# A change to a kernel

A Trainium2 kernel in Tile. Each change is traced through the code before it is run; then its result is given, and at the end why.

## The inputs

From the reference program:

~~~python
D_MODEL = 1024
BATCH = 1
SEQ = 512
DEPTH = 2
DEC_BATCH = 8
DEC_SEQ = 8
PAST_LEN = 4096
PAGE_SIZE = 128
N_EVEN = (DEPTH + 1) // 2
N_ODD = DEPTH // 2
H_A = 4
DK_A = 128
DV_A = 128
W_A = H_A * DV_A
H_B = 4
W_B = D_MODEL // 2
BLK_B = W_B // H_B
LRU_C = 8.0
CONV_W = 4
D_INNER_C = 2 * D_MODEL
P_C = 64
H_C = D_INNER_C // P_C
N_C = 128
G_C = 4
HPG_C = H_C // G_C
CONV_DIM_C = D_INNER_C + 2 * G_C * N_C
IN_C = D_INNER_C + CONV_DIM_C + H_C
IN_EVEN = 2 * H_A * DK_A + 2 * W_A + 2 * W_B
D_FF = -(-8 * D_MODEL // (3 * 256)) * 256
PLE_DIM = 256
CHUNK = 64
EPS = 1e-6
F32 = jnp.float32
kernel_name = 'hgrn2_rglru_mamba2_hybrid_step'
~~~

The reference program's inputs, by name, type and shape:

~~~text
x_prompt: float32 [1, 512, 1024]
x_sample: float32 [8, 8, 1024]
state_hgrn: float32 [1, 8, 4, 128, 128]
state_lru_h: float32 [1, 8, 512]
state_lru_conv: float32 [1, 8, 3, 512]
state_ssm: float32 [1, 8, 32, 64, 128]
state_ssm_conv: float32 [1, 8, 3, 3072]
p_prompt: float32 [2, 1, 512, 256]
p_sample: float32 [2, 8, 8, 256]
g_mix: float32 [2, 1024]
g_ffn: float32 [2, 1024]
g_ple: float32 [2, 1024]
g_final: float32 [1024]
w_even_in: float32 [1, 1024, 3072]
hgrn_lb: float32 [1, 512]
hgrn_gnorm: float32 [1, 512]
lru_conv_w: float32 [1, 4, 512]
lru_conv_b: float32 [1, 512]
lru_wa: float32 [1, 4, 128, 128]
lru_ba: float32 [1, 4, 128]
lru_wx: float32 [1, 4, 128, 128]
lru_bx: float32 [1, 4, 128]
lru_lam: float32 [1, 512]
w_even_out: float32 [1, 1024, 1024]
ssm_in: float32 [1, 1024, 5152]
ssm_conv_w: float32 [1, 4, 3072]
ssm_conv_b: float32 [1, 3072]
ssm_dt_bias: float32 [1, 32]
ssm_a_log: float32 [1, 32]
ssm_d: float32 [1, 32]
ssm_gnorm: float32 [1, 2048]
ssm_out: float32 [1, 2048, 1024]
ffn_w1: float32 [2, 1024, 2816]
ffn_w3: float32 [2, 1024, 2816]
ffn_w2: float32 [2, 2816, 1024]
ple_up: float32 [2, 256, 1024]
ple_gate: float32 [2, 1024, 1024]
~~~

## The kernel

This version passes the check below. Parts that the changes do not touch are left out, as marked.

~~~python
import math
from contextlib import ExitStack
import numpy as np
import concourse.bacc as _bacc
import concourse.bass as bass
import concourse.tile as tile
from concourse import mybir
from concourse._compat import with_exitstack
from concourse.bass_utils import run_bass_kernel_spmd
F = mybir.dt.float32
R = mybir.dt.float32r
I32 = mybir.dt.int32
U8 = mybir.dt.uint8
AF = mybir.ActivationFunctionType
OP = mybir.AluOpType
P = 128
D = 1024
KD = D // P
SEQ = 512
NB = 8
LB = 8
T = SEQ + NB * LB
HF = T // 2
NCH = SEQ // P
EPS = 1e-6
DFF = 2816
NF = DFF // P
CW = 4
LRU_C = 8.0
NH = 4
TP = (CW - 1) + SEQ + NB * (CW - 1 + LB)
TC = TP - (CW - 1)
SB0 = SEQ + CW - 1
SBW = CW - 1 + LB
NG = 4
RAW, WPRE = 2, 3
UPB, UB, YB, EB, ECB, LOOK = 1, 7, 12, 1, 1, 2
OUT_AT = {4: [(0, range(0, 4))], 5: [(0, range(4, 8))], 8: [(1, range(0, 4))], 9: [(1, range(4, 8))],
          12: [(2, range(0, 3))], 13: [(2, range(3, 5))], 14: [(2, range(5, 7))], 15: [(2, range(7, 8)), (3, range(8))]}
GT = [[4 * g, 4 * g + 1, 4 * g + 2, 4 * g + 3, 16 + g, 20 + g] for g in range(NG)]
LEVELS = (64, 32, 16, 8, 4, 2, 1)
def param_table():
    names = [("g_mix", 2 * KD), ("g_ffn", 2 * KD), ("g_ple", 2 * KD), ("g_final", KD), ("lb", 4), ("gnorm", 4),
             ("lcw", 16), ("lcb", 4), ("lba", 4), ("lbx", 4), ("lam", 4), ("scw", 96), ("scb", 24), ("sgn", 16),
             ("sd", 16), ("dtb", 1), ("alog", 1), ("lh0", 4 * NB)]
    off, at = {}, 0
    for n, w in names:
        off[n] = at
        at += w
    return off, at
PAR, NPAR = param_table()
def const_table():
    names = [("ident", P), ("ones", P), ("smask", T), ("tri", P), ("tri8", 64), ("blk", NB), ("vblk", NB), ("sel", 32), ("psel", 64)]
    off, at = {}, 0
    for n, w in names:
        off[n] = at
        at += w
    return off, at
CST, NCST = const_table()
@with_exitstack
def trunk(ctx, tc, a, stop=None):
    nc = tc.nc
    V, S, G, PE = nc.vector, nc.scalar, nc.gpsimd, nc.tensor
    cp = ctx.enter_context(tc.tile_pool(name="const", bufs=1))
    wp = ctx.enter_context(tc.tile_pool(name="weights", bufs=2))
    ac = ctx.enter_context(tc.tile_pool(name="acts", bufs=16))
    tp = ctx.enter_context(tc.tile_pool(name="tmp", bufs=2))
    pm = ctx.enter_context(tc.tile_pool(name="pmm", bufs=2, space=bass.MemoryType.PSUM))
    pq = ctx.enter_context(tc.tile_pool(name="psc", bufs=2, space=bass.MemoryType.PSUM))
    cst = cp.tile([P, NCST], F, name="cst")
    par = cp.tile([P, NPAR], F, name="par")
    x = [cp.tile([P, T], F, name=f"x{k}") for k in range(KD)]
# ... lines 73 to 77 left out
    def c_(name, w, rows=P):
        return cst[:rows, CST[name]:CST[name] + w]
# ... lines 80 to 82 left out
    def pcol(name, i=0, n=1):
        return par[:, PAR[name] + i:PAR[name] + i + n]
    def v2(t):
        return t.rearrange("p (a b) -> p a b", a=2)
    def seqs(t, w):
        return t[:, SEQ:].rearrange("p (b w) -> p b w", w=w)
    def smp_in(up):
        return up[:, SB0:].rearrange("p (b w) -> p b w", w=SBW)
    def smp_out(u):
        return smp_in(u)[:, :, :LB]
    def pad_evac(up, ps, r, buf):
        smp = smp_in(up)
        G.memset(up[:, :3], 0.0)
        G.tensor_copy(smp[:, :, :3], buf.rearrange("p (b w) -> p b w", w=3))
        V.tensor_tensor(up[:, 3:3 + HF], ps[:, 0, :], r[:, :HF], op=OP.mult)
        V.tensor_tensor(up[:, 3 + HF:3 + SEQ], ps[:, 1, :SEQ - HF], r[:, HF:SEQ], op=OP.mult)
        V.tensor_tensor(smp[:, :, 3:], ps[:, 1, SEQ - HF:].rearrange("p (b w) -> p b w", w=LB), seqs(r, LB), op=OP.mult)
    def conv_state(up, out):
        G.tensor_copy(out[:, :3], up[:, SEQ:SEQ + 3])
        G.tensor_copy(out[:, 3:].rearrange("p (b w) -> p b w", w=3), smp_in(up)[:, :, SBW - 3:])
    def tmp(tag, bufs=2, w=T, dt=F):
        return tp.tile([P, w], dt, tag=tag, name=tag, bufs=bufs)
    def bank(name="s", tag="s"):
        return pq.tile([P, 512], F, tag=tag, name=name)
    def split(src, pool, tag, scale=None, n=T, bufs=None):
        hi = pool.tile([P, n], R, tag=tag + "h", name=tag + "h", bufs=bufs)
        lo = pool.tile([P, n], R, tag=tag + "l", name=tag + "l", bufs=bufs)
        if scale is None:
            S.activation(hi, src, AF.Copy)
            V.tensor_tensor(lo, src, hi.bitcast(F), op=OP.subtract)
        else:
            S.activation(hi, src, AF.Copy, scale=scale)
            V.scalar_tensor_tensor(lo, src, scale, hi.bitcast(F), op0=OP.mult, op1=OP.subtract)
        return hi, lo
    def wraw(ap, kt):
        raw = wp.tile([P, 1024], F, tag="raw", name="wraw", bufs=RAW)[:, :kt * P]
        nc.sync.dma_start(raw, ap)
        return raw
    def wsplit(raw, kt, pool, bufs):
        hi = pool.tile([P, 1024], R, tag="whi", name="whi", bufs=bufs)[:, :kt * P]
        lo = pool.tile([P, 1024], R, tag="wlo", name="wlo", bufs=bufs)[:, :kt * P]
        S.activation(hi, raw, AF.Copy)
        V.tensor_tensor(lo, raw, hi.bitcast(F), op=OP.subtract)
        return hi, lo
    def wload(ap, kt):
        return wsplit(wraw(ap, kt), kt, wp, 2)
    def mm_half(ps, wts, acts, s, last_first=False):
        n = len(acts)
        for j, k in enumerate(reversed(range(n)) if last_first else range(n)):
            m = acts[k]
            wh, wl = wts[k // 8]
            cols = slice((k % 8) * P, (k % 8 + 1) * P)
            h, l = (t[s] if isinstance(t, tuple) else t[:, s * HF:(s + 1) * HF] for t in m)
            for i, (w, v) in enumerate(((wh, h), (wh, l), (wl, h))):
                PE.matmul(ps, w[:, cols], v, start=(j == 0 and i == 0), stop=(j == n - 1 and i == 2))
    def wtiles(ap, n):
        return [wload(ap[:, k * P:min(k + 8, n) * P], min(8, n - k)) for k in range(0, n, 8)]
    def gemm(ap, acts, by_half=True, last_first=False):
        ps = pm.tile([P, 2, 512], F, tag="mm", name="mm")
        n = len(acts)
        if not by_half:
            for k0 in range(0, n, 6):
                kt = min(6, n - k0)
                wh, wl = wload(ap[:, k0 * P:(k0 + kt) * P], kt)
                for j in range(kt):
                    k = k0 + j
                    h, l = acts[k]
                    for i, (w, m) in enumerate(((wh, h), (wh, l), (wl, h))):
                        for s in range(2):
                            PE.matmul(ps[:, s, :HF], w[:, j * P:(j + 1) * P], m[:, half(s)],
                                      start=(k == 0 and i == 0), stop=(k == n - 1 and i == 2))
            return ps[:, :, :HF]
        wts = wtiles(ap, n)
        for s in range(2):
            mm_half(ps[:, s, :HF], wts, acts, s, last_first)
        return ps[:, :, :HF]
    def chunk(c):
        return slice(c * P, (c + 1) * P) if c < NCH else slice(SEQ, T)
    def rnorm(accs, n, lo, hi, outs):
        w = hi - lo
        nch = -(-w // P)
        last = w - (nch - 1) * P
        ps = bank("ssq")
# ... lines 166 to 169 left out
        ms = tp.tile([P, nch], F, tag="ms", name="ms")
        y = tp.tile([P, nch], F, tag="ry", name="ry")
        t = tp.tile([P, nch], F, tag="rt", name="rt")
        V.tensor_scalar(ms, ps[:, :nch], 1.0 / n, EPS, op0=OP.mult, op1=OP.add)
        V.tensor_scalar(t.bitcast(I32), ms.bitcast(I32), 1, None, op0=OP.logical_shift_right)
        V.tensor_scalar(y.bitcast(I32), t.bitcast(I32), -1.0, float(0x5F3759DF), op0=OP.mult, op1=OP.add)
        for _ in range(3):
            V.scalar_tensor_tensor(t, y, -0.5, y, op0=OP.mult, op1=OP.mult)
            V.tensor_tensor(t, t, ms, op=OP.mult)
            V.scalar_tensor_tensor(y, t, 1.5, y, op0=OP.add, op1=OP.mult)
        dg = tmp("t1", 2)
        f = nch - 1
        V.tensor_tensor(dg[:, :f * P].rearrange("p (c m) -> p c m", m=P), ident[:, None, :].to_broadcast([P, f, P]),
                        y[:, :f, None].to_broadcast([P, f, P]), op=OP.mult)
        V.tensor_scalar(dg[:, f * P:w], ident[:, P - last:], y[:, f:], None, op0=OP.mult)
        for b0 in range(0, w, 512):
            b1 = min(w, b0 + 512)
            pb = bank("rbc")
            for c0 in range(b0, b1, P):
                c1 = min(w, c0 + P)
                PE.matmul(pb[:, c0 - b0:c1 - b0], ones, dg[:, c0:c1], start=True, stop=True)
            for out, sc in outs:
                S.activation(out[:, lo + b0:lo + b1], pb[:, :b1 - b0], AF.Copy, scale=sc)
    def half(s):
        return slice(s * HF, (s + 1) * HF)
    class XIn:
        def __init__(self, gname=None, gi=0, norm=True):
            self.gname, self.gi, self.norm = gname, gi, norm
            self.parts = [[[None, None], [None, None]] for _ in range(KD)]
            self.r = None
        def cut(self, s, k):
            scale = None if self.gname is None else pcol(self.gname, self.gi + k)
            hi, lo = split(x[k][:, half(s)], ac, "xa", scale=scale, n=HF)
            self.parts[k][0][s], self.parts[k][1][s] = hi, lo
        def half(self, s):
            if self.norm:
                if self.r is None:
                    self.r = tmp("rb", 2)
                acc = tp.tile([P, HF], F, tag="ach", name="ach", bufs=1)
            for k in range(KD):
                self.cut(s, k)
                if self.norm:
                    square_add(acc, x[k][:, half(s)], k == 0)
                if k % 4 == 3:
                    yield
            if self.norm:
                rnorm([acc], D, s * HF, (s + 1) * HF, [(self.r, 1.0)])
        def whole(self):
            self.r = tmp("rb", 2)
            acc = tmp("acc", 1)
            for k in range(KD):
                square_add(acc, x[k], k == 0)
                self.cut(0, k)
            rnorm([acc], D, 0, T, [(self.r, 1.0)])
            for k in range(KD):
                self.cut(1, k)
            return self
        def both(self):
            for s in range(2):
                run(self.half(s))
            return self
        @property
        def acts(self):
            return [(tuple(h), tuple(l)) for h, l in self.parts]
    def run(gen):
        for _ in gen:
            pass
    def square_add(acc, src, first):
        if first:
            S.activation(acc, src, AF.Square)
        else:
            sq = tmp("t2", 2)[:, :src.shape[-1]]
            S.activation(sq, src, AF.Square)
            V.tensor_tensor(acc, acc, sq, op=OP.add)
    def out_proj(w, acts, r=None, by_half=True, last_first=True, ms=range(KD)):
        for m in ms:
            ps = gemm(w[m], acts, by_half, last_first)
            for s in range(2):
                xh, src = x[m][:, half(s)], ps[:, s]
                if r is not None:
                    t = tmp("t1", 2)[:, :HF]
                    V.tensor_tensor(t, src, r[:, half(s)], op=OP.mult)
                    G.tensor_tensor(xh, xh, t, op=OP.add)
                else:
                    V.tensor_tensor(xh, src, xh, op=OP.add)
    def wcols(w, k0, n):
        return [w[m][:, k0 * P:(k0 + n) * P] for m in range(KD)]
    def transpose_chunks(src, dst):
        ps = bank("tr")
        for c in range(NCH):
            PE.transpose(ps[:, chunk(c)], src[:, chunk(c)], ident)
        S.activation(dst[:, :NCH, :], ps.rearrange("p (c m) -> p c m", c=NCH), AF.Copy)
        ps = bank("trs")
        PE.transpose(ps[:64, :P], src[:, SEQ:T], ident)
        S.activation(dst[:64, NCH, :], ps[:64, :P], AF.Copy)
    def even_mixer():
        xin = XIn("g_mix", 0).both()
        acts, r = xin.acts, xin.r
        w_in, w_out = a["w_ein"], a["w_eout"]
        with ExitStack() as es:
            hp = es.enter_context(tc.tile_pool(name="even", bufs=2))
            msk = hp.tile([P, 8, P], U8, tag="msk", name="msk", bufs=1)
            raw = wp.tile([P, 1024], F, tag="raw", name="mraw", bufs=RAW)
            nc.sync.dma_start(raw, a["msk"])
            V.tensor_copy(msk.rearrange("p a b -> p (a b)"), raw)
            lbt = hp.tile([P, 16], F, tag="lbt", name="lbt", bufs=1)
# ... lines 276 to 285 left out
            gn4 = hp.tile([P, NH], F, tag="gn4", name="gn4", bufs=1)
            V.tensor_scalar(gn4, pcol("gnorm", 0, NH), 0.25, None, op0=OP.mult)
            def lru_consts():
                n = 4
                t = hp.tile([P, 40], F, tag="lruc", name="lruc", bufs=1)
# ... lines 291 to 311 left out
            lcv = hp.tile([P, NH, NB * 3], F, tag="lcv", name="lcv", bufs=1)
            nc.sync.dma_start(lcv, a["lc0"])
            lco = hp.tile([P, NH, 27], F, tag="lco", name="lco", bufs=1)
            lho = hp.tile([P, NH, 9], F, tag="lho", name="lho", bufs=1)
            lw = hp.tile([P, 8, P], F, tag="lw", name="lw", bufs=1)
            nc.sync.dma_start(lw, a["w_lru"])
            def lru(i):
                ub = gemm(w_in[20 + i], acts)
                up = hp.tile([P, TP], F, tag="up", name="up", bufs=1)
                pad_evac(up, ub, r, lcv[:, i, :])
                conv_state(up, lco[:, i, :])
                ut = hp.tile([P, TP], F, tag="lu", name="lu", bufs=1)
# ... lines 324 to 328 left out
                def gate(wi, bias):
                    ps = pm.tile([P, 2, 512], F, tag="mm", name="gate")
                    for s in range(2):
                        PE.matmul(ps[:, s, :TC // 2], lw[:, wi, :], u[:, s * (TC // 2):(s + 1) * (TC // 2)],
                                  start=True, stop=True)
                    th = hp.tile([P, TC], F, tag="lt", name="lt", bufs=3)
                    S.activation(v2(th), ps[:, :, :TC // 2], AF.Tanh, bias=bias, scale=0.5)
                    return th
# ... lines 337 to 340 left out
                av = hp.tile([P, TC], F, tag="lt", name="la", bufs=3)
# ... lines 342 to 348 left out
                st = hp.tile([P, 9], F, tag="lst", name="lst", bufs=1)
# ... lines 350 to 360 left out
                yg = hp.tile([P, T], F, tag="yo", name="yo", bufs=8)
# ... lines 362 to 366 left out
            def head(h):
                fz = gemm(w_in[4 + h], acts)
                z = hp.tile([P, T], F, tag="hz", name="hz", bufs=3)
                V.tensor_tensor(v2(z), fz, v2(r), op=OP.mult)
                t1 = hp.tile([P, T], F, tag="ht", name="ht", bufs=2)
                t2 = hp.tile([P, T], F, tag="ht", name="ht2", bufs=2)
# ... lines 373 to 383 left out
                b = hp.tile([P, T], F, tag="hb", name="hb", bufs=3)
# ... lines 385 to 387 left out
                q = hp.tile([P, T], F, tag="hq", name="hq", bufs=3)
# ... lines 389 to 396 left out
                vt = hp.tile([P, 5, P], F, tag="vt", name="vt", bufs=2)
                transpose_chunks(v, vt)
                yield
                am = hp.tile([P, SEQ + 64], F, tag="am", name="am", bufs=2)
                G.memset(am, 0.0)
                def scores(lhs, rhs, li, sample):
                    ps = bank("lev")
                    for c in range(NCH):
                        PE.matmul(ps[:, chunk(c)], lhs[:, chunk(c)], rhs[:, chunk(c)], start=True, stop=True)
                    V.copy_predicated(am[:, :SEQ].rearrange("p (c m) -> p c m", c=NCH),
                                      msk[:, li:li + 1, :].to_broadcast([P, NCH, P]),
                                      ps.rearrange("p (c m) -> p c m", c=NCH))
                    if sample:
                        ps = bank("levs")
                        PE.matmul(ps[:64, :64], lhs[:, SEQ:T], rhs[:, SEQ:T], start=True, stop=True)
                        V.copy_predicated(am[:64, SEQ:], msk[:64, li, :64], ps[:64, :64])
                scores(k, q, 7, True)
                yield
                for li, m in enumerate(LEVELS):
                    w = T if m <= 4 else SEQ
                    nb = w // (2 * m)
                    def lv(t_):
                        return t_[:, :w].rearrange("p (n h m) -> p n h m", h=2, m=m)
                    d = hp.tile([P, T], F, tag="hd", name="hd", bufs=2)
                    mt = hp.tile([P, T], F, tag="hm", name="hm", bufs=2)
# ... lines 422 to 436 left out
                g = hp.tile([P, T], F, tag="yo", name="yo", bufs=8)
# ... lines 438 to 441 left out
                eb = hp.tile([P, T], F, tag="heb", name="heb", bufs=2)
                S.activation(eb, b, AF.Exp)
                G.tensor_tensor(q, q, eb, op=OP.mult)
                d = hp.tile([P, T], F, tag="hd", name="hdk", bufs=2)
# ... lines 446 to 451 left out
                kt = hp.tile([P, 5, P], F, tag="kt", name="kt", bufs=1)
# ... lines 453 to 456 left out
                for c in range(NCH):
# ... lines 458 to 462 left out
                    ns = hp.tile([P, P], F, tag="st", name="st", bufs=2)
# ... lines 464 to 470 left out
                s0 = hp.tile([P, NB, P], F, tag="s0", name="s0", bufs=2)
# ... lines 472 to 477 left out
                vb = hp.tile([64, NB, P], F, tag="vb", name="vb", bufs=1)
# ... lines 479 to 493 left out
                o = hp.tile([P, T], F, tag="ho", name="ho", bufs=1)
# ... lines 495 to 505 left out
            def split_out(os):
                parts = [[split(o[:, half(s)], ac, "xa", n=HF) for s in range(2)] for o in os]
                return [tuple(zip(*p)) for p in parts]
            def proj_b():
                acts_b = split_out(ob)
                for m in range(KD):
                    out_proj(wcols(w_out, 4, 4), acts_b, ms=[m])
                    yield
            for _ in range(3):
                next(heads[0])
            for k in range(NH + 1):
                lev = heads[k] if k < NH else iter(())
                tail = heads[k - 1] if k else iter(())
                fill = [t_ for t_ in (heads[k + 1:k + 2] + lrus[k:k + 1])]
                if k == NH:
                    nc.sync.dma_start(a["lco"], lco)
                    nc.sync.dma_start(a["lho"], lho)
                    fill = [proj_b()]
                todo = [0] * 8 if len(fill) == 1 else [1, 0, 1, 0, 1, 0, 1]
                for i in range(8):
                    if k < NH:
                        next(lev)
                    next(tail, None)
                    if todo:
                        next(fill[todo.pop(0)], None)
            out_proj(wcols(w_out, 0, 4), split_out(oa))
    def odd_mixer(xin):
        acts, r = xin.acts, xin.r
        w_in, w_out = a["w_sin"], a["w_sout"]
        with ExitStack() as es:
            hp = es.enter_context(tc.tile_pool(name="odd", bufs=2))
            kp = hp.tile([P, 137], F, tag="kp", name="kp", bufs=1)
# ... lines 538 to 543 left out
            cpads = [hp.tile([P, 2, 4, 32], F, tag=f"cpad{i}", name="cpad", bufs=1) for i in range(2)]
            for t_ in cpads:
                G.memset(t_, 0.0)
            sel = hp.tile([P, 32], R, tag="sel", name="sel", bufs=1)
            S.activation(sel, c_("sel", 32), AF.Copy)
            pd = gemm(a["w_dt"], acts)
            dt = hp.tile([P, T], F, tag="u", name="dt", bufs=UB)
            V.tensor_tensor(v2(dt), pd, v2(r), op=OP.mult)
            e = tmp("t1", 2)
            u = tmp("t1", 2)
            l = tmp("t2", 2)
            S.activation(e, dt, AF.Abs, bias=pcol("dtb"))
            S.activation(e, e, AF.Exp, scale=-1.0)
            V.tensor_scalar(u, e, 1.0, None, op0=OP.add)
            S.activation(l, u, AF.Ln)
            V.scalar_tensor_tensor(u, u, -1.0, e, op0=OP.add, op1=OP.subtract)
            V.tensor_tensor(l, l, u, op=OP.subtract)
            V.tensor_scalar(dt, dt, pcol("dtb"), 0.0, op0=OP.add, op1=OP.max)
            V.tensor_tensor(dt, dt, l, op=OP.add)
            la = tmp("t2", 2)
            V.tensor_scalar(la, dt, aneg, None, op0=OP.mult)
            cum = hp.tile([P, T], F, tag="u", name="cum", bufs=UB)
            V.tensor_tensor_scan(cum, smask, la, 0.0, op0=OP.mult, op1=OP.add)
            chl = hp.tile([P, T], R, tag="chl", name="chl", bufs=1)
            S.activation(chl, cum, AF.Copy)
            V.tensor_tensor(chl[32:64, :], cum[32:64, :], chl[32:64, :].bitcast(F), op=OP.subtract)
            wd = tmp("t2", 2)
            cp3, wp3 = (t_[:32, :SEQ].rearrange("p (c m) -> p c m", m=P) for t_ in (cum, wd))
            V.tensor_tensor(wp3, cp3[:, :, P - 1:P].to_broadcast([32, NCH, P]), cp3, op=OP.subtract)
            cs3, ws3 = (t_[:32, SEQ:].rearrange("p (c m) -> p c m", m=LB) for t_ in (cum, wd))
            V.tensor_tensor(ws3, cs3[:, :, LB - 1:LB].to_broadcast([32, NB, LB]), cs3, op=OP.subtract)
            S.activation(wd[:32, :], wd[:32, :], AF.Exp)
            tm = hp.tile([P, 3, 5, 32], F, tag="tm", name="tm", bufs=1)
            for i, (src, sc) in enumerate(((dt, 1.0), (cum, 1.0), (wd, 1.0))):
                ps = bank("tmp")
                for c in range(5):
                    cc = chunk(c)
                    n = cc.stop - cc.start
                    PE.transpose(ps[:n, c * 32:(c + 1) * 32], src[:32, cc], ident[:32, :32])
                S.activation(tm[:, i, :NCH, :], ps[:, :P].rearrange("p (c h) -> p c h", h=32), AF.Copy, scale=sc)
                S.activation(tm[:64, i, NCH, :], ps[:64, P:P + 32], AF.Copy, scale=sc)
            dtT, cuT, wT = tm[:, 0], tm[:, 1], tm[:, 2]
            pe_ = hp.tile([P, 2 * P], F, tag="dupb", name="ecp", bufs=1)[:32, :P]
            G.memset(pe_, 0.0)
            G.tensor_copy(pe_.rearrange("p (i w) -> p i w", w=32)[:, :, :16],
                          cum[:32, SEQ:].rearrange("p (i w) -> p i w", w=16))
            S.activation(pe_, pe_, AF.Exp)
            ps = bank("ect")
            PE.transpose(ps[:, :32], pe_, ident[:32, :32])
            ecT = hp.tile([P, 32], F, tag="ecT", name="ecT", bufs=1)
            S.activation(ecT, ps[:, :32], AF.Copy)
            ps = bank("el")
            for c in range(12):
                o = c * P + P - 1 if c < NCH else SEQ + (c - NCH) * LB + LB - 1
                PE.matmul(ps[:, c * 32:(c + 1) * 32], chl[:, o:o + 1].to_broadcast([P, P]), sel, start=True, stop=True)
            el = hp.tile([P, 12, 32], F, tag="el", name="el", bufs=1)
            S.activation(el, ps[:, :384].rearrange("p (c h) -> p c h", h=32), AF.Exp)
            def dup(src, rows=P, f=None, tag="dup"):
                n = 2 if f is None else 1
                tok = src[:rows, SEQ:] if f is None else src[:rows, SEQ + 32 * f:SEQ + 32 * f + 32]
                d = hp.tile([P, n * P], F, tag=tag, name="dup", bufs=1)
                V.tensor_copy(d[:rows].rearrange("p (f d t) -> p f d t", f=n, d=4),
                              tok.rearrange("p (f t) -> p f t", f=n)[:, :, None, :].to_broadcast([rows, n, 4, 32]))
                return d
            dws = hp.tile([P, 2, 32], F, tag="dws", name="dws", bufs=1)
            V.tensor_tensor(wd[:32, SEQ:], dt[:32, SEQ:], wd[:32, SEQ:], op=OP.mult)
            pd = dup(wd, 32, tag="dupb")
            ps = bank("dws")
            for f in range(2):
                PE.transpose(ps[:, f * 32:(f + 1) * 32], pd[:32, f * P:(f + 1) * P], ident[:32, :32])
            S.activation(dws, ps[:, :64].rearrange("p (f h) -> p f h", f=2), AF.Copy)
            def tile_of(tag, bufs, w=T, dt=F):
                return hp.tile([P, w], dt, tag=tag, name=tag, bufs=bufs)
            def unit_tile(dt=F):
                return hp.tile([P, T], dt, tag="u", name="u", bufs=UB)
            def box(tag, bufs, a_, w=P, dt=F):
                return hp.tile([P, a_, w], dt, tag=tag, name=tag, bufs=bufs)
            def conv_tile(i, out, scv, sco):
                ps = gemm(w_in[16 + i], acts)
                up = tile_of("up", UPB, TP)
                pad_evac(up, ps, r, scv)
                conv_state(up, sco)
                u = tile_of("cu", 1, TP)
                uc = u[:, :TC]
                V.tensor_scalar(uc, up[:, :TC], cw[:, i:i + 1], cb_[:, i:i + 1], op0=OP.mult, op1=OP.add)
                for k in range(1, CW):
                    V.scalar_tensor_tensor(uc, up[:, k:k + TC], cw[:, 24 * k + i:24 * k + i + 1], uc, op0=OP.mult, op1=OP.add)
                S.activation(up[:, :TC], uc, AF.Tanh)
                V.scalar_tensor_tensor(out[:, :SEQ], up[:, :SEQ], 1.0, u[:, :SEQ], op0=OP.add, op1=OP.mult)
                V.scalar_tensor_tensor(seqs(out, LB), smp_out(up), 1.0, smp_out(u), op0=OP.add, op1=OP.mult)
            class Group:
                pass
            def bc_conv(g):
                q = Group()
                q.g, q.ya = g, []
                q.scv = hp.tile([P, 6, 24], F, tag="scv", name="scv", bufs=2)
                nc.sync.dma_start(q.scv, a["sc0"][g])
                q.sco = hp.tile([P, 6, 27], F, tag="sco", name="sco", bufs=2)
                q.B = tile_of("bf", 1)
                conv_tile(16 + g, q.B, q.scv[:, 4, :], q.sco[:, 4, :])
                q.C = tile_of("cf", 2)
                conv_tile(20 + g, q.C, q.scv[:, 5, :], q.sco[:, 5, :])
                return q
            def prelude(q):
                g, Bf, Cf = q.g, q.B, q.C
                q.bt = box("bt", 1, NCH)
                ps = bank("tr")
                for c in range(NCH):
                    PE.transpose(ps[:, chunk(c)], Bf[:, chunk(c)], ident)
                S.activation(q.bt, ps.rearrange("p (c m) -> p c m", c=NCH), AF.Copy)
                q.gm = tile_of("gm", 1)
                ps = bank("g")
                for c in range(NCH):
                    PE.matmul(ps[:, chunk(c)], Bf[:, chunk(c)], Cf[:, chunk(c)], start=True, stop=True)
                V.tensor_tensor(q.gm[:, :SEQ].rearrange("p (c m) -> p c m", m=P), ps.rearrange("p (c m) -> p c m", m=P),
                                c_("tri", P)[:, None, :].to_broadcast([P, NCH, P]), op=OP.mult)
                ps = bank("gs")
                PE.matmul(ps[:64, :64], Bf[:, SEQ:], Cf[:, SEQ:], start=True, stop=True)
                V.tensor_tensor(q.gm[:64, SEQ:], ps[:64, :64], c_("tri8", 64, 64), op=OP.mult)
                q.cpad = cpads[g % 2]
                for j in range(2):
                    src = Cf[:, SEQ:].rearrange("p (i j l) -> p j i l", j=2, l=LB)[:, j]
                    G.tensor_copy(q.cpad[:, j, :, j * LB:(j + 1) * LB], src)
                bq = dup(Bf, tag="dupb")
                q.bm = hp.tile([P, 2, 4, P], R, tag="bm", name="bm", bufs=1)
                ps = bank("bts")
                for f in range(2):
                    PE.transpose(ps[:, f * P:(f + 1) * P], bq[:, f * P:(f + 1) * P], ident)
                br = tile_of("br", 1, 2 * P, R)
                S.activation(br, ps[:, :2 * P], AF.Copy)
                V.tensor_tensor(br[64:96], ps[64:96, :2 * P], br[64:96].bitcast(F), op=OP.subtract)
                for f in range(2):
                    G.tensor_tensor(q.bm[:, f], br.bitcast(F)[:, None, f * P:(f + 1) * P].to_broadcast([P, 4, P]),
                                    c_("blk", 4)[:, :, None].to_broadcast([P, 4, P]), op=OP.mult)
            def x_conv(q, m):
                xs = unit_tile()
                conv_tile(4 * q.g + m, xs, q.scv[:, m, :], q.sco[:, m, :])
                if m == 3:
                    nc.sync.dma_start(a["sco"][q.g], q.sco)
                return xs
            def z_gate(q, m):
                pz = gemm(w_in[4 * q.g + m], acts)
                zt = unit_tile()
                V.tensor_tensor(v2(zt), pz, v2(r), op=OP.mult)
                th = tmp("t1", 2)
                S.activation(th, zt, AF.Tanh, scale=0.5)
                V.scalar_tensor_tensor(zt, th, 1.0, zt, op0=OP.add, op1=OP.mult)
                return zt
            def scan(q, m, xs, sz):
                h0 = q.g * 8 + 2 * m
                hs = slice(h0, h0 + 2)
                u = 4 * q.g + m
                def chd(t_):
                    return t_.rearrange("p c (h q) -> p c h q", q=64)
                def hb(t3, c, rows=P):
                    n = c.stop - c.start
                    return t3[:rows, c, hs][:, :, :, None].to_broadcast([rows, n, 2, 64])
                s0 = box("s0", 2, NB)
                nc.sync.dma_start(s0, a["ss0"][u])
                pt = bank("xt").rearrange("p (c m) -> p c m", m=P)
                for c in range(NCH):
                    PE.transpose(pt[:, c, :], xs[:, chunk(c)], ident)
                xd = box("xd", 2, 5)
                V.tensor_tensor(chd(xd[:, :NCH]), chd(pt), hb(dtT, slice(0, NCH)), op=OP.mult)
                xh = box("xh", 1, NCH)
                G.tensor_tensor(chd(xh), chd(xd[:, :NCH]), hb(wT, slice(0, NCH)), op=OP.mult)
                pt = bank("xts").rearrange("p (c m) -> p c m", m=P)
                PE.transpose(pt[:64, 0, :], xs[:, SEQ:], ident)
                dx = dup(xs)
                for f in range(2):
                    PE.transpose(pt[:, 1 + f, :], dx[:, f * P:(f + 1) * P], ident)
                V.tensor_tensor(chd(xd[:64, NCH:]), chd(pt[:64, :1]), hb(dtT, slice(NCH, NCH + 1), 64), op=OP.mult)
                xf = box("xf", 1, 2)
                V.tensor_tensor(chd(xf), chd(pt[:, 1:3]), hb(dws, slice(0, 2)), op=OP.mult)
                xr = box("xr", 2, 2, P, R)
                S.activation(xr, xf, AF.Copy)
                V.tensor_tensor(xr[32:64], xf[32:64], xr[32:64].bitcast(F), op=OP.subtract)
                pd = bank("ds").rearrange("p (c m) -> p c m", m=P)
                for c in range(NCH):
# ... lines 723 to 725 left out
                for c in range(1, NCH):
                    for j in range(2):
                        o = slice(64 * j, 64 * j + 64)
                        V.scalar_tensor_tensor(st[:, c, o], st[:, c - 1, o], el[:, c, h0 + j:h0 + j + 1], pd[:, c, o],
                                               op0=OP.mult, op1=OP.add)
                nc.sync.dma_start(a["ssp"][:, h0 * 64:(h0 + 2) * 64], st[:, NCH - 1, :])
                yield
                yi = bank("yi")
                for b in range(NB):
# ... lines 735 to 737 left out
                V.tensor_tensor(chd(ys), chd(yi[:, None, :P]), ecT[:, None, hs][:, :, :, None].to_broadcast([P, 1, 2, 64]),
                                op=OP.mult)
                G.tensor_tensor(chd(s0), chd(s0), hb(el, slice(NCH, NCH + NB)), op=OP.mult)
                for f in range(2):
                    ps = bank("us").rearrange("p (j m) -> p j m", m=P)
                    for j in range(4):
                        PE.matmul(ps[:, j, :], q.bm[:, f, j, :], xr[:, f, :], start=True, stop=True)
                    V.tensor_tensor(s0[:, 4 * f:4 * f + 4], s0[:, 4 * f:4 * f + 4], ps, op=OP.add)
                nc.sync.dma_start(a["sss"][u], s0)
                es = hp.tile([64, 2, 64], F, tag="es", name="es", bufs=2)
                ps = bank("cbs")
                for j in range(2):
                    PE.matmul(ps[:64, j * 64:(j + 1) * 64], sel[:, h0 + j:h0 + j + 1].to_broadcast([P, 64]), chl[:, SEQ:],
                              start=True, stop=True)
                for j in range(2):
                    S.activation(es[:, j, :], ps[:64, j * 64:(j + 1) * 64], AF.Relu, bias=cuT[:64, NCH, h0 + j:h0 + j + 1],
# ... lines 754 to 756 left out
                E = box("E", EB, 2, SEQ)
                Ec = box("Ec", ECB, 2, SEQ - P)
                for j in range(2):
                    h = h0 + j
                    cb = bank("cb")
                    PE.matmul(cb, sel[:, h:h + 1].to_broadcast([P, P]), chl[:, :SEQ], start=True, stop=True)
                    for c in range(NCH):
                        S.activation(E[:, j, chunk(c)], cb[:, chunk(c)], AF.Relu, bias=cuT[:, c, h:h + 1], scale=-1.0)
                    S.activation(Ec[:, j, :], cb[:, P:], AF.Exp)
                S.activation(E, E, AF.Exp, scale=-1.0)
                V.tensor_tensor(E, E, q.gm[:, None, :SEQ].to_broadcast([P, 2, SEQ]), op=OP.mult)
                G.tensor_tensor(Ec, Ec, q.C[:, None, P:SEQ].to_broadcast([P, 2, SEQ - P]), op=OP.mult)
                rows = [slice(64 * j, 64 * j + 64) for j in range(2)]
                yq = bank("yq", "o")
                PE.matmul(yq[:, :64], ys[:, 0, :], c_("psel", 64), start=True, stop=False)
                for j in range(2):
                    PE.matmul(yq[rows[j], :64], xd[:64, NCH, rows[j]], es[:, j, :], start=False, stop=True)
                yp = bank("yp", "o")
                for c in range(NCH):
                    for j in range(2):
                        PE.matmul(yp[rows[j], chunk(c)], xd[:, c, rows[j]], E[:, j, chunk(c)], start=True, stop=(c == 0))
                    for j in range(2 if c else 0):
                        PE.matmul(yp[rows[j], chunk(c)], st[:, c - 1, rows[j]], Ec[:, j, chunk(c - 1)], start=False, stop=True)
                sd = pcol("sd", u)
                y = xs
                V.scalar_tensor_tensor(y[:, :SEQ], y[:, :SEQ], sd, yp, op0=OP.mult, op1=OP.add)
                V.scalar_tensor_tensor(y[:, SEQ:], y[:, SEQ:], sd, yq[:, :64], op0=OP.mult, op1=OP.add)
                G.tensor_tensor(y, y, sz, op=OP.mult)
                scale = sgh[:, u:u + 1]
                last = q.g == NG - 1
                if last:
                    q.ya.append(tuple(zip(*[split(y[:, half(s)], ac, "xa", scale=scale, n=HF) for s in range(2)])))
                else:
                    hi, lo = (hp.tile([P, T], R, tag="ya", name="ya", bufs=YB) for _ in range(2))
                    S.activation(hi, y, AF.Copy, scale=scale)
                    q.ya.append((hi, lo))
                if m == 0:
                    q.acc = tmp("acc", 1)
                    S.activation(q.acc, y, AF.Square)
                else:
                    sq = tmp("t2", 2)
                    S.activation(sq, y, AF.Square)
                    V.tensor_tensor(q.acc, q.acc, sq, op=OP.add)
                if not last:
                    V.scalar_tensor_tensor(lo, y, scale, hi.bitcast(F), op0=OP.mult, op1=OP.subtract)
            def group_norm(q):
                q.rg = tmp("rb", 2)
                rnorm([q.acc], 4 * 512, 0, T, [(q.rg, 1.0)])
            def group_out(q, ms):
                out_proj(wcols(w_out, 4 * q.g, 4), q.ya, q.rg, ms=ms)
            groups, xs, zs = {}, {}, {}
            units = 4 * NG
            def feed(u):
                if u < units and u not in xs:
                    if u % 4 == 0:
                        groups[u // 4] = bc_conv(u // 4)
                    xs[u] = x_conv(groups[u // 4], u % 4)
            def gate(u):
                if u < units:
                    zs[u] = z_gate(groups[u // 4], u % 4)
            for u in range(LOOK):
                feed(u)
            prelude(groups[0])
            gate(0)
            for u in range(units):
                q = groups[u // 4]
                if u % 4 == 0 and u:
                    prelude(q)
                sc = scan(q, u % 4, xs[u], zs[u])
                next(sc)
                if u % 4 == 0 and u:
                    group_norm(groups[u // 4 - 1])
                for _ in sc:
                    pass
                if u == units - 1:
                    group_norm(q)
                feed(u + LOOK)
                gate(u + 1)
                for g_, ms in OUT_AT.get(u, []):
                    group_out(groups[g_], ms)
    def ffn(i):
        xin = XIn("g_ffn", i * KD).whole()
        acts, r = xin.acts, xin.r
        w1, w3, w2 = a["w1"][i], a["w3"][i], a["w2"][i]
        with tc.tile_pool(name=f"ffn{i}", bufs=11) as hp:
            for part in range(2):
                hs = []
                for f in range(part * 11, part * 11 + 11):
                    p1 = gemm(w1[f], acts)
                    u = tmp("t1", 2)
                    V.tensor_tensor(v2(u), p1, v2(r), op=OP.mult)
                    s = tmp("t2", 2)
                    S.activation(s, u, AF.Silu)
                    p3 = gemm(w3[f], acts)
                    V.tensor_tensor(s, s, r, op=OP.mult)
                    V.tensor_tensor(v2(s), p3, v2(s), op=OP.mult)
                    hs.append(split(s, hp, "h"))
                out_proj(wcols(w2, part * 11, 11), hs, by_half=False)
    def ple_up(i, hp):
        pa = []
        for k in range(2):
            pt = tmp("t1", 2)
            nc.sync.dma_start(pt, a["pT"][i][:, k, :])
            pa.append(split(pt, hp, "pa", bufs=2))
        ev = [[hp.tile([P, 2, HF], F, tag="ev", name="ev", bufs=8) for _ in range(KD // 2)] for _ in range(2)]
        for m in range(KD):
            pe = gemm(a["wup"][i][m], pa)
            for s in range(2):
                S.activation(ev[s][m // 2][:, m % 2, :], pe[:, s], AF.Copy, scale=0.5)
        return ev
    def ple(i, ha, ev, after):
        with tc.tile_pool(name=f"pleb{i}", bufs=KD - WPRE) as hb:
            acts = XIn(norm=False).both().acts
            wts = []
            for m in range(KD):
                raw = wraw(a["wg"][i][m], KD)
                wts.append([wsplit(raw, KD, *((ha, WPRE) if m < WPRE else (hb, KD - WPRE)))])
            def chain(s, acc):
                r = tmp("rb", 2)
                rnorm([acc[:, :HF], acc[:, HF:]], D, s * HF, (s + 1) * HF, [(r, 1.0)])
                yield
                for m in range(KD):
                    v = ev[s][m // 2][:, m % 2, :]
                    eng = G if m % 2 else V
                    eng.tensor_tensor(v, v, r[:, half(s)], op=OP.mult)
                    xs_ = x[m][:, half(s)]
                    V.scalar_tensor_tensor(xs_, v, pcol("g_ple", i * KD + m), xs_, op0=OP.mult, op1=OP.add)
                yield from after(s)
            prev = iter(())
            for s in range(2):
                acc = tmp("acc", 1)
                for j in range(KD // 2):
                    pg = pm.tile([P, 2, 512], F, tag="mm", name="mmg")
                    for q in range(2):
                        mm_half(pg[:, q, :HF], wts[2 * j + q], acts, s)
                    th = tmp("t2", 2)
                    v = ev[s][j]
                    S.activation(v2(th), pg[:, :, :HF], AF.Tanh, scale=0.5)
                    V.scalar_tensor_tensor(v, v2(th), 1.0, v, op0=OP.add, op1=OP.mult)
                    square_add(acc, v.rearrange("p a b -> p (a b)"), j == 0)
                    next(prev, None)
                run(prev)
                prev = chain(s, acc)
            run(prev)
    def final(s):
        acc = tp.tile([P, HF], F, tag="ach", name="ach", bufs=1)
        for k in range(KD):
            square_add(acc, x[k][:, half(s)], k == 0)
        yield
        r = tmp("rb", 2)
        rnorm([acc], D, s * HF, (s + 1) * HF, [(r, 1.0)])
        yield
        for k in range(KD):
            xs_ = x[k][:, half(s)]
            V.scalar_tensor_tensor(xs_, xs_, pcol("g_final", k), r[:, half(s)], op0=OP.mult, op1=OP.mult)
            nc.sync.dma_start(a["yT"][:, k, half(s)], xs_)
    def dump():
        for k in range(KD):
            nc.sync.dma_start(a["yT"][:, k, :], x[k])
    mid = XIn("g_mix", KD)
    for i, mixer, after in ((0, even_mixer, mid.half), (1, lambda: odd_mixer(mid), final)):
# ... lines 918 to 920 left out
        with tc.tile_pool(name=f"plea{i}", bufs=WPRE) as ha:
# ... lines 922 to 928 left out
def tilew(w):
    k, m = w.shape
    return np.ascontiguousarray(w.reshape(k // P, P, m // P, P).transpose(2, 1, 0, 3)).reshape(m // P, P, k)
def fm(v):
    return np.ascontiguousarray(v.T.reshape(-1, P, v.shape[0]).transpose(1, 0, 2))
def cols(v):
    return np.asarray(v).reshape(-1, P).T
def consts():
# ... lines 937 to 951 left out
        same = i[:, None] // (2 * w) == i[None, :] // (2 * w)
        m[:, li, :] = same & (i[:, None] // w % 2 == 0) & (i[None, :] // w % 2 == 1)
    m[:, 7, :] = np.eye(P)
    return c, m.reshape(P, -1)
def pack(i):
    i = {k: np.asarray(v) for k, v in i.items()}
    cst, msk = consts()
    par = np.zeros((P, NPAR), np.float32)
    def put(name, v):
        par[:, PAR[name]:PAR[name] + v.shape[1]] = v
# ... lines 962 to 974 left out
    put("dtb", cols(np.tile(i["ssm_dt_bias"][0], 4)))
    put("alog", cols(np.tile(i["ssm_a_log"][0], 4)))
    put("lh0", i["state_lru_h"][0].reshape(NB, NH, P).transpose(2, 1, 0).reshape(P, -1))
    m = {"cst": cst, "msk": msk, "par": par}
    m["xT"] = fm(np.concatenate([i["x_prompt"][0], i["x_sample"].reshape(-1, D)]))
    m["pT"] = np.stack([fm(np.concatenate([i["p_prompt"][l, 0], i["p_sample"][l].reshape(-1, 256)])) for l in range(2)])
    m["w_ein"] = tilew(i["w_even_in"][0])
    m["w_eout"] = tilew(i["w_even_out"][0])
    m["w_lru"] = np.ascontiguousarray(np.concatenate([i["lru_wa"][0], i["lru_wx"][0]]).transpose(1, 0, 2))
    for n, s in (("w1", "ffn_w1"), ("w3", "ffn_w3"), ("w2", "ffn_w2"), ("wup", "ple_up"), ("wg", "ple_gate")):
        m[n] = np.stack([tilew(i[s][l]) for l in range(2)])
    m["hg0"] = np.ascontiguousarray(i["state_hgrn"][0].transpose(1, 2, 0, 3))
    m["lc0"] = np.ascontiguousarray(i["state_lru_conv"][0].reshape(NB, 3, NH, P).transpose(3, 2, 0, 1)).reshape(P, NH, 24)
    m["w_sin"] = tilew(i["ssm_in"][0][:, :5120])
    m["w_dt"] = tilew(np.tile(i["ssm_in"][0][:, 5120:], (1, 4)))[0]
    m["w_sout"] = tilew(i["ssm_out"][0])
    m["ss0"] = np.ascontiguousarray(i["state_ssm"][0].reshape(NB, 4 * NG, P, P).transpose(1, 3, 0, 2))
    m["sc0"] = np.ascontiguousarray(i["state_ssm_conv"][0].reshape(NB, 3, 24, P).transpose(3, 2, 0, 1)).reshape(P, 24, 24)
    m["sc0"] = np.stack([m["sc0"][:, GT[g]] for g in range(NG)])
    return m
OUTS = {"yT": (P, KD, T), "hgp": (NH, P, P), "hgs": (NH, P, NB, P), "lco": (P, NH, 27), "lho": (P, NH, 9),
        "ssp": (P, 2048), "sss": (4 * NG, P, NB, P), "sco": (NG, P, 6, 27)}
def kernel(**inputs):
    m = pack(inputs)
    nc = _bacc.Bacc("TRN2", target_bir_lowering=False, num_devices=1)
    aps = {n: nc.dram_tensor(n, v.shape, mybir.dt.from_np(v.dtype), kind="ExternalInput").ap() for n, v in m.items()}
    for n, s in OUTS.items():
        aps[n] = nc.dram_tensor(n, s, F, kind="ExternalOutput").ap()
    with tile.TileContext(nc, schedule_with_timeline_sim=True) as tc:
        trunk(tc, aps)
    o = run_bass_kernel_spmd(nc, [m], core_ids=[0]).results[0]
    y = np.ascontiguousarray(o["yT"].transpose(2, 1, 0)).reshape(T, D)
    c = np.ascontiguousarray
    hgs = c(o["hgs"].transpose(2, 0, 1, 3))[None]
    lh = c(o["lho"].transpose(2, 1, 0)).reshape(1 + NB, 512)
    lc = c(o["lco"].reshape(P, NH, 1 + NB, 3).transpose(2, 3, 1, 0)).reshape(1 + NB, 3, 512)
    ssp = c(o["ssp"].reshape(P, 32, 64).transpose(1, 2, 0))[None, None]
    sss = c(o["sss"].reshape(4 * NG, P, NB, 2, 64).transpose(2, 0, 3, 4, 1)).reshape(1, NB, 32, 64, P)
    sc = np.empty((P, 24, 27), np.float32)
    for g in range(NG):
        sc[:, GT[g]] = o["sco"][g]
    sc = c(sc.reshape(P, 24, 1 + NB, 3).transpose(2, 3, 1, 0)).reshape(1 + NB, 3, 3072)
    return (y[None, :SEQ], y[SEQ:].reshape(NB, LB, D), o["hgp"][None, None], hgs, lh[None, :1], lh[None, 1:],
            lc[None, :1], lc[None, 1:], ssp, sss, sc[None, :1], sc[None, 1:])
~~~

## The check

Each version is built for the chip and then run in the instruction-level simulator with its race detector on. The run must end, and the outputs must be finite and agree with the reference within bounds. A version can fail by a data race, a semaphore race, a deadlock, NaN or inf, wrong values, a read of memory that it has not written, or a refusal by the build. The simulator fills memory that was never written with NaN and refuses most reads of bytes that still belong to an earlier tile. Tile gives a tile its slot at its first write; tiles of one tag take their slots in the order in which the code first writes them, while other ready work may be reordered; a deadlock over slots is found when the kernel is built. The race detector takes semaphore waits and drains, with what follows from them, as order. Queue order serves between TensorE's matmuls and transposes, except in the row-tile case below; on another engine it does not order a compute instruction's write after an earlier compute instruction's read, whatever the distance. It also counts as data races, when nothing orders them, two engines on one PSUM bank and 32-partition quadrant, reads included; two matmuls from different row tiles of one tiling mode into one bank and quadrant; and two Pool instructions in which different Q7 cores both read or both write the same 16 partitions, the cores being counted from each operand's start partition. A wait on an engine's compute instruction covers its earlier compute instructions. Most reads of SBUF or PSUM bytes last written under another tensor's name are refused, padding included.

## Change 1, to the kernel above

~~~diff
--- before.py
+++ after.py
@@ -34,8 +34,9 @@
 SBW = CW - 1 + LB
 NG = 4
 RAW, WPRE = 2, 3
-UPB, UB, YB, EB, ECB, LOOK = 1, 7, 12, 1, 1, 2
-OUT_AT = {4: [(0, range(0, 4))], 5: [(0, range(4, 8))], 8: [(1, range(0, 4))], 9: [(1, range(4, 8))],
+UPB, XSB, SZB, YB, EB, ECB, LOOK, GLOOK = 1, 4, 3, 10, 1, 1, 2, 0
+PIPE = [(1, 1), (0, 1), (1, 1), (0, 1)]
+OUT_AT = {4: [(0, range(8))], 8: [(1, range(8))],
           12: [(2, range(0, 3))], 13: [(2, range(3, 5))], 14: [(2, range(5, 7))], 15: [(2, range(7, 8)), (3, range(8))]}
 GT = [[4 * g, 4 * g + 1, 4 * g + 2, 4 * g + 3, 16 + g, 20 + g] for g in range(NG)]
 LEVELS = (64, 32, 16, 8, 4, 2, 1)
@@ -547,7 +548,7 @@
             sel = hp.tile([P, 32], R, tag="sel", name="sel", bufs=1)
             S.activation(sel, c_("sel", 32), AF.Copy)
             pd = gemm(a["w_dt"], acts)
-            dt = hp.tile([P, T], F, tag="u", name="dt", bufs=UB)
+            dt = hp.tile([P, T], F, tag="sz", name="dt", bufs=SZB)
             V.tensor_tensor(v2(dt), pd, v2(r), op=OP.mult)
             e = tmp("t1", 2)
             u = tmp("t1", 2)
@@ -562,7 +563,7 @@
             V.tensor_tensor(dt, dt, l, op=OP.add)
             la = tmp("t2", 2)
             V.tensor_scalar(la, dt, aneg, None, op0=OP.mult)
-            cum = hp.tile([P, T], F, tag="u", name="cum", bufs=UB)
+            cum = hp.tile([P, T], F, tag="sz", name="cum", bufs=SZB)
             V.tensor_tensor_scan(cum, smask, la, 0.0, op0=OP.mult, op1=OP.add)
             chl = hp.tile([P, T], R, tag="chl", name="chl", bufs=1)
             S.activation(chl, cum, AF.Copy)
@@ -614,8 +615,6 @@
             S.activation(dws, ps[:, :64].rearrange("p (f h) -> p f h", f=2), AF.Copy)
             def tile_of(tag, bufs, w=T, dt=F):
                 return hp.tile([P, w], dt, tag=tag, name=tag, bufs=bufs)
-            def unit_tile(dt=F):
-                return hp.tile([P, T], dt, tag="u", name="u", bufs=UB)
             def box(tag, bufs, a_, w=P, dt=F):
                 return hp.tile([P, a_, w], dt, tag=tag, name=tag, bufs=bufs)
             def conv_tile(i, out, scv, sco):
@@ -676,20 +675,20 @@
                     G.tensor_tensor(q.bm[:, f], br.bitcast(F)[:, None, f * P:(f + 1) * P].to_broadcast([P, 4, P]),
                                     c_("blk", 4)[:, :, None].to_broadcast([P, 4, P]), op=OP.mult)
             def x_conv(q, m):
-                xs = unit_tile()
+                xs = tile_of("xs", XSB)
                 conv_tile(4 * q.g + m, xs, q.scv[:, m, :], q.sco[:, m, :])
                 if m == 3:
                     nc.sync.dma_start(a["sco"][q.g], q.sco)
                 return xs
             def z_gate(q, m):
                 pz = gemm(w_in[4 * q.g + m], acts)
-                zt = unit_tile()
+                zt = tile_of("sz", SZB)
                 V.tensor_tensor(v2(zt), pz, v2(r), op=OP.mult)
                 th = tmp("t1", 2)
                 S.activation(th, zt, AF.Tanh, scale=0.5)
                 V.scalar_tensor_tensor(zt, th, 1.0, zt, op0=OP.add, op1=OP.mult)
                 return zt
-            def scan(q, m, xs, sz):
+            def scan(q, m, xs):
                 h0 = q.g * 8 + 2 * m
                 hs = slice(h0, h0 + 2)
                 u = 4 * q.g + m
@@ -744,6 +743,7 @@
                         PE.matmul(ps[:, j, :], q.bm[:, f, j, :], xr[:, f, :], start=True, stop=True)
                     V.tensor_tensor(s0[:, 4 * f:4 * f + 4], s0[:, 4 * f:4 * f + 4], ps, op=OP.add)
                 nc.sync.dma_start(a["sss"][u], s0)
+                yield
                 es = hp.tile([64, 2, 64], F, tag="es", name="es", bufs=2)
                 ps = bank("cbs")
                 for j in range(2):
@@ -766,6 +766,7 @@
                 S.activation(E, E, AF.Exp, scale=-1.0)
                 V.tensor_tensor(E, E, q.gm[:, None, :SEQ].to_broadcast([P, 2, SEQ]), op=OP.mult)
                 G.tensor_tensor(Ec, Ec, q.C[:, None, P:SEQ].to_broadcast([P, 2, SEQ - P]), op=OP.mult)
+                yield
                 rows = [slice(64 * j, 64 * j + 64) for j in range(2)]
                 yq = bank("yq", "o")
                 PE.matmul(yq[:, :64], ys[:, 0, :], c_("psel", 64), start=True, stop=False)
@@ -781,7 +782,7 @@
                 y = xs
                 V.scalar_tensor_tensor(y[:, :SEQ], y[:, :SEQ], sd, yp, op0=OP.mult, op1=OP.add)
                 V.scalar_tensor_tensor(y[:, SEQ:], y[:, SEQ:], sd, yq[:, :64], op0=OP.mult, op1=OP.add)
-                G.tensor_tensor(y, y, sz, op=OP.mult)
+                G.tensor_tensor(y, y, zs[u], op=OP.mult)
                 scale = sgh[:, u:u + 1]
                 last = q.g == NG - 1
                 if last:
@@ -817,21 +818,26 @@
             for u in range(LOOK):
                 feed(u)
             prelude(groups[0])
-            gate(0)
+            for u in range(1 + GLOOK):
+                gate(u)
+            scans = {}
+            def step(u, n):
+                if u >= units:
+                    return
+                if u not in scans:
+                    if u % 4 == 0 and u:
+                        prelude(groups[u // 4])
+                    scans[u] = scan(groups[u // 4], u % 4, xs[u])
+                for _ in range(n):
+                    next(scans[u], None)
+            step(0, 2)
             for u in range(units):
-                q = groups[u // 4]
-                if u % 4 == 0 and u:
-                    prelude(q)
-                sc = scan(q, u % 4, xs[u], zs[u])
-                next(sc)
-                if u % 4 == 0 and u:
-                    group_norm(groups[u // 4 - 1])
-                for _ in sc:
-                    pass
-                if u == units - 1:
-                    group_norm(q)
+                for du, n in PIPE:
+                    step(u + du, n)
+                if u % 4 == 3:
+                    group_norm(groups[u // 4])
                 feed(u + LOOK)
-                gate(u + 1)
+                gate(u + 1 + GLOOK)
                 for g_, ms in OUT_AT.get(u, []):
                     group_out(groups[g_], ms)
     def ffn(i):
~~~

### Trace

1. Hunks in order.
- Constants: `UB` becomes `XSB=4`, `SZB=3`; `YB` goes from 12 to 10; `GLOOK=0`; `PIPE` is new; `OUT_AT` puts all of group 0 at unit 4 and all of group 1 at unit 8.
- `dt` and `cum` move from tag "u" to tag "sz" (3 slots).
- `unit_tile` is removed. `x_conv` uses tag "xs" (4 slots), `z_gate` uses tag "sz".
- `scan` loses its `sz` argument and reads `zs[u]` late.
- Two yields are added in `scan`: after the `sss` DMA, and after the `Ec` multiply.
- The driver loop: `step`, `scans`, `PIPE`, and a group norm after every fourth unit.

2. Segments of `scan`. A runs to the yield after the `ssp` DMA. B covers `yi`, `ys`, the `us` banks and the `sss` store. C covers `cbs`, `es`, `cb`, `E`, `Ec`. D covers `yq`, `yp`, `y` and the `ya` splits. `step(0, 2)` emits A0 B0. Trip u emits A(u+1), C(u), B(u+1), D(u). So trip 0 is A1 C0 B1 D0, trip 1 is A2 C1 B2 D1, and trip 15 is C15 D15, since `if u >= units: return` drops unit 16.

3. Do names exist when used? `feed(0)`, `feed(1)` and `gate(0)` run first. A(u+1) needs `xs[u+1]`, fed at trip u-1 through `feed(u + LOOK)`. D(u) needs `zs[u]`, gated at trip u-1. At trip 3, `groups[1]` was made by `feed(4)` at trip 2. In `scan`, the local `u = 4 * q.g + m` is the unit number, so `zs[u]` is the right gate. Python indices all resolve.

4. "sz" slots: `dt`, `cum`, then `zt` of unit 0 fill three. `zt` of unit 1 can take the slot of `dt` or of `cum`; the last printed read of `dt` is `wd[:32, SEQ:] = dt * wd`, in the setup. `cum` is last read for `pe_`. Thereafter at most two gates are alive. The three slots suffice on the printed reads.

5. "xs" slots: at trip u, D(u) still uses `xs[u]` as `y`, `xs[u+1]` has been read by A, and `feed(u+2)` writes a third. Four slots are enough.

6. "ya" slots: group 0 takes 8, D4 takes 9 and 10, and `OUT_AT[4]` emits every read of group 0 before D5 needs a slot. At unit 8 group 1 repeats this; group 2's eight tiles stay until unit 15, and group 3 takes the `last` path with tag "xa". 10 is the exact need, with no cycle.

7. "rb" has two slots: `r` holds one, `rg` the other. At trip 15 `group_norm(groups[3])` precedes the last reader of group 2's `rg` in `group_out(groups[2], range(7, 8))`. That reader's matmuls use tag "mm", and the earlier driver also called the norm first at `units - 1`. It only delays the new `rg` evacuation.

8. Buffers of single depth across the interleave. `E` and `Ec` have one slot: C(u+1) comes after D(u), so they do not overlap. `xd` has two slots, with `xd[u]` read in D(u) and `xd[u+1]` written in A(u+1): two alive, enough. `xr` has two and is read in B only. `s0` has two. `st` and `ys` are allocated in unprinted lines, so their depth is not judged.

9. Now the group tiles from `prelude`: `q.bt = box("bt", 1, NCH)`, `q.gm = tile_of("gm", 1)`, `q.bm` with `bufs=1`. Where does `prelude` of the next group fall? At trip 3 the first pair of `PIPE` is (1, 1): `step(4, 1)` finds 4 not in `scans`, and `u % 4 == 0 and u` holds, so `prelude(groups[1])` is traced, then A4. Only then comes `step(3, 1)`, which is C3.
- `bm` of group 0: last read in B3, which trip 2 traced. No overlap.
- `gm` of group 0: C3 contains `V.tensor_tensor(E, E, q.gm[:, None, :SEQ]...)`, traced after the new group's `gm` writes. The old tile has a reader later in the code than the first write of its successor in the only slot.

10. Is that fatal, or can the scheduler run C3 first? C3's multiply is other work and may move ahead if its inputs are ready. Its input `E` comes from `cb = bank("cb")`, and `bank` allocates with `tag="s"` from pool `psc`, two slots. The tag is shared by all names except those given "o". First writes within tag "s" keep code order: `tr`, `g`, `gs`, `bts` in `prelude(groups[1])`; `xt`, `xts`, `ds` in A4; then `cbs`, `cb` in C3.

11. By hand, from trip 3 with earlier banks free:
- `tr` takes a slot and is evacuated by `S.activation(q.bt, ps...)`; its slot is freed.
- `g` takes a slot. Its only reader is `V.tensor_tensor(q.gm[:, :SEQ]..., tri)`, the first write of the new `gm`. This waits for the old `gm` to be released, which waits for C3's multiply.
- `gs` takes the other slot. Its reader `V.tensor_tensor(q.gm[:64, SEQ:], ps[:64, :64], ...)` writes the same `gm` tile and also cannot run.
- `bts` needs a slot, and both are held. `xt`, `xts`, `ds`, `cbs`, `cb` stand behind it.
- C3's `cb` therefore never gets a bank, `E` is never formed, and the old `gm` is never released.

12. Can the cycle open? The two-slot depth is from `pq` with `bufs=2`; `bank` passes no other depth. Tag "o" does not help: `cb` and `cbs` are on "s". Having `cb` written before `g` would break the order of first writes in the tag. In the earlier driver `prelude(q)` ran after `for _ in sc: pass` had finished unit 3, so the old `gm` had no later reader. The cycle is new, and step 9's overlap closes it.

13. Remaining changes: the final gate multiply on Pool takes only SBUF operands; `yq` and `yp` keep tag "o". The new yields add no instructions, and no semaphores are written by hand. SBUF falls: 7 "u" tiles become 4 + 3, and "ya" loses two tiles.

14. Weighing: the cycle through `gm` (one slot) and tag "s" (two slots) rests on printed lines, with no dependence on the hidden parts of `scan`. It is met while Tile schedules the kernel, before any value is simulated. No earlier refusal was found. The forecast is a deadlock over slots, at trip 3, found at the build.

Verdict before the run: it deadlocks (chance of passing: 4 in 100).

### Result

The version deadlocked.

~~~text
DeadlockException: Deadlock detected!
Tile s0_10839 (needed by I-10840, InstDMACopy from kernel.py::701) is waiting for a slot of tag 's0' (without tag= or offset=, a tile's tag is its name) of pool 'odd' (bufs=2); all of that tag's slots are held by s0_10010, s0_10294.
Tile bts_10002 (needed by I-10003, InstMatmult from kernel.py::670) is waiting for a slot of tag 's' of pool 'psc' (bufs=2); all of that tag's slots are held by g_9988, gs_9994.
Tile gm_9987 (needed by I-9993, InstTensorTensor from kernel.py::657) is waiting for a slot of tag 'gm' (without tag= or offset=, a tile's tag is its name) of pool 'odd' (bufs=1); all of that tag's slots are held by gm_8938.
Tile dup_10307 (needed by I-10308, InstTensorCopy from kernel.py::606) is waiting for a slot of tag 'dup' (without tag= or offset=, a tile's tag is its name) of pool 'odd' (bufs=1); all of that tag's slots are held by dup_10023.
Tile whi_10620 (needed by I-10622, InstActivation from kernel.py::125) is waiting for a slot of tag 'whi' (without tag= or offset=, a tile's tag is its name) of pool 'weights' (bufs=2); all of that tag's slots are held by whi_10546, whi_10583.
Tile up_11267 (needed by I-11268, InstMemset from kernel.py::96) is waiting for a slot of tag 'up' (without tag= or offset=, a tile's tag is its name) of pool 'odd' (bufs=1); all of that tag's slots are held by up_11013.
Tile wraw_10692 (needed by I-10693, InstDMACopy from kernel.py::120) is waiting for a slot of tag 'raw' of pool 'weights' (bufs=2); all of that tag's slots are held by wraw_10618, wraw_10655.
If the tiles on a line above must be live at the same time, raise bufs= for their tag or give some of them another tag.
  line 1009, in kernel: with tile.TileContext(nc, schedule_with_timeline_sim=True) as tc:
~~~

## Trying a fix

Steps 9 to 11 found it: gm_9987 waits for gm_8938 in tag gm (bufs=1), while g_9988 and gs_9994 hold tag s and bts_10002 waits. A second gm slot covers the overlap and keeps PIPE's order; the other printed group tiles have enough slots.

~~~diff
--- before.py
+++ after.py
@@ -651,5 +651,5 @@
                     PE.transpose(ps[:, chunk(c)], Bf[:, chunk(c)], ident)
                 S.activation(q.bt, ps.rearrange("p (c m) -> p c m", c=NCH), AF.Copy)
-                q.gm = tile_of("gm", 1)
+                q.gm = tile_of("gm", 2)
                 ps = bank("g")
                 for c in range(NCH):
~~~

The new gm can be written while C3 still reads the old one, so g and gs drain and cb gets a bank. Group 2's gm needs group 0's slot, long free. The extra 2304 bytes per partition leave tags u, sz, xs, ya and gm one tile below the original total. In the last group xs 12 to 14 may wait together for xa slots while xs 15 is alive too, exactly four. The unprinted depths of st and ys remain a risk. Chance of passing: 86 in 100.

The patched version passed the check.

The pass confirms that one more `gm` slot cures the fault and leaves `PIPE` as written. It also bears out that the unprinted depths suffice in the check; the patched version was not run on a chip. It gives up 2304 bytes per partition. "the other printed group tiles have enough slots" guessed at left-out lines for `bt`, whose readers are not printed; with one slot it passed.

## Why change 1 failed

The rule is Tile's: a tile takes its slot at its first write, and tiles of one tag are first written in code order, and the slot comes free only after the last use of the old tile. A refill that waits for a later reader can therefore never start when that reader itself stands behind the refill's banks and these hold every slot of their tag. In the earlier kernel `for _ in sc: pass` finished each unit before the next `prelude(q)`, so one `gm` slot was enough.

On a chip. The build stops while the instructions are being ordered, so no program exists and nothing reaches a chip.

The trace in hindsight. The forecast was right, by the real cause. Steps 9 to 12 decided it. Recounted: the segment order A(u+1), C(u), B(u+1), D(u), the 4 + 3 slots, the 10 `ya` tiles and the trip of the first prelude inside the loop all hold.

Two side remarks are false on the printed lines, and neither touches the verdict. Step 7 ends with a delay of the new `rg`, but the last printed read of `r` is in `gate(15)`, traced at trip 14 and needed by D15, so the slot of `r` is free for group 3's `rg`. Step 8 says that `xr` is read in B only, but the subtraction into `xr[32:64]` in A reads it too; its two slots still suffice.

The first result settles that one `gm` slot is contested. Step 8 left `st` and `ys` unjudged because their lines are left out, and step 9 lists `bt` without closing it. The patched version, which changes the depth of `gm` alone, passed, so none of these three stops the build or the check. That the first trip affected is u = 3 is likely, since the message gives no trip.

To carry over. When a unit's body is split and interleaved with the next one, check each slot that is refilled at a group boundary. A last reader in the old group that is traced after the refill is safe only if it can run first. If it needs something that comes free or is formed only after the refill, such as a PSUM bank of the tag that the refill itself uses, trace the reader before the refill or give the tile one more slot.
